# A change to a kernel

A Trainium2 kernel in raw Bass. Each change is traced through the code before it is run; then its result is given, and at the end why.

## The inputs

From the reference program:

~~~python
D_MODEL = 1024
BATCH = 1
SEQ = 512
DEPTH = 2
HEAD_DIM = 64
A_HEADS = 8
B_HEADS = 4
DILATED_CONFIGS = ((128, 1), (512, 4), (2048, 16))
MAX_WINDOW = 2048
Q_BLOCK = 128
A_WIDTH = A_HEADS * HEAD_DIM
B_QK_WIDTH = B_HEADS * 2 * HEAD_DIM
B_V_WIDTH = B_HEADS * 2 * HEAD_DIM
ATTN_IN = 3 * A_WIDTH + 2 * B_QK_WIDTH + B_V_WIDTH
ATTN_OUT = A_WIDTH + B_V_WIDTH
ATTN_SPLITS = (A_WIDTH, 2 * A_WIDTH, 3 * A_WIDTH, 3 * A_WIDTH + B_QK_WIDTH, 3 * A_WIDTH + 2 * B_QK_WIDTH)
LRU_WIDTH = D_MODEL
LRU_BLOCKS = 8
LRU_BLOCK_WIDTH = LRU_WIDTH // LRU_BLOCKS
LRU_C = 8.0
REC_CONV = 4
FFN_DIM = 3 * D_MODEL
FFN_CONV = 3
N_EVEN = (DEPTH + 1) // 2
N_ODD = DEPTH // 2
NORM_EPS = 1e-6
NEG_INF = -1e30
CHUNK = 64
A_HEADS_2 = 4
A_W = A_HEADS_2 * HEAD_DIM
A_LEFT_CHUNKS = 8
A_MAX_REL = 128
B_Q_LORA = 256
B_KV_LORA = 128
B_NOPE = 64
B_ROPE = 32
B_V = 64
ROPE_THETA = 10000.0
C_HEADS = 4
C_W = C_HEADS * HEAD_DIM
FORGET_BIAS_MEAN = 3.0
CONV_CH = 256
CONV_K = 31
N_BRANCH = 4
def setup_inputs(seed=0):
    out = dict(first_inputs(seed))
    for name, value in second_inputs(seed + 1).items():
        if name != "x":
            out[name + "_2"] = value
    return out
def setup_inputs(seed=0):
    import zlib
    import numpy as np
    out = dict(_drawn_inputs(seed))
    spreads = {}
    factors = {'a_q_norm': 8.0,
     'a_k_norm': 8.0,
     'b_q_norm': 3.624,
     'b_k_norm': 3.981,
     'b_sub_norm': 3.399,
     'b_lam_q1': 8.0,
     'rec_norm': 4.439,
     'rec_gate_a_b': 8.0,
     'rec_gate_x_b': 8.0,
     'ffn_conv_b': 4.51,
     'b_gate_2': 8.0,
     'rel_bias_2': 5.346,
     'g_q_lat_2': 8.0,
     'g_kv_lat_2': 8.0,
     'b_dw_2': 4.952,
     'g_conv_ln_2': 9.099,
     'b_conv_ln_2': 26.928,
     'b_forget_2': 34.472,
     'g_ffn_2': 2.755}
    for name, (base, spread) in spreads.items():
        noise = np.random.default_rng([zlib.crc32(name.encode()), seed]).standard_normal(out[name].shape)
        drawn = base * np.exp(spread * noise) if base else spread * noise
        out[name] = __import__('jax').numpy.asarray(drawn.astype(out[name].dtype))
    for name, factor in factors.items():
        out[name] = (out[name] * factor).astype(out[name].dtype)
    return out
~~~

## The kernel

This version passes the check below. Parts that the changes do not touch are left out, as marked.

~~~python
import math
from contextlib import ExitStack
import numpy as np
import concourse.bass as bass
from concourse import mybir
F32 = mybir.dt.float32
F32R = mybir.dt.float32r
I32 = mybir.dt.int32
ALU = mybir.AluOpType
ACT = mybir.ActivationFunctionType
P = 128
S = 512
# ... lines 13 to 24 left out
    def tick(self, *events, by=1):
        self.n += by
        for event in events:
            self.at[event] = self.n
        return self.sem, by
class Blank:
    def then_inc(self, sem, by):
        pass
    def wait_ge(self, sem, value):
        pass
# ... lines 35 to 41 left out
    def wait_ge(self, signal, event=None):
        value = signal.n if event is None else signal.at[event] if self.counted else signal.at.get(event, 0)
        if self.seen.get(signal, 0) < value:
            self.seen[signal] = value
            self.on.wait_ge(signal.sem, value)
# ... lines 47 to 88 left out
def program(nc, x_in, small_in, fixed_in, heads_in, rel_in, pos_in, out):
    lay, nsmall = small_layout()
    ctx = ExitStack()
    with ctx:
# ... lines 93 to 104 left out
        with nc.sbuf_tensor("att", [P, 32, S], F32) as att:
            pass
        hid = sb("hid", [P, 32, S], F32R)
# ... lines 108 to 114 left out
        tmp = sb("tmp", [P, 10, S])
# ... lines 116 to 122 left out
        banks = [ctx.enter_context(nc.psum_tensor(f"ps{i}", [P, S], F32)) for i in range(8)]
# ... lines 124 to 137 left out
        sp8, s1, s2, s3, s4 = (spb[:, i, :] for i in range(5))
# ... lines 139 to 158 left out
        low = signal("low")
# ... lines 160 to 165 left out
        taps = signal("taps")
        vec = signal("vec")
        step = signal("step")
# ... lines 169 to 171 left out
        def hi_lo(buf, k):
            return buf[:, 2 * k, :], buf[:, 2 * k + 1, :]
        xr = [hi_lo(xs, k) for k in range(8)]
# ... lines 175 to 190 left out
        def mat(name, layer, c0, kn=8, segs=None, lead=()):
            return [(name, (layer,) + lead, P * k, segs or [(c0, c0 + P)]) for k in range(kn)]
# ... lines 193 to 251 left out
        after = unit_steps(3)
# ... lines 253 to 255 left out
        for p, n, after in ((3, 3, unit_steps(4)), (4, 6, unit_steps(5)), (5, 10, vb_steps(0))):
# ... lines 257 to 264 left out
        after = unit_steps(7)
# ... lines 266 to 312 left out
        def first_slot(u):
            return [2 * u % 4, (2 * u + 1) % 4] if u < 4 else [u % 4]
        def blocks_of(u):
            return range(NB * u, NB * u + NB)
        tslots = [btab[:, 0, :], btab[:, 1, :], tmp[:, 8, :], tmp[:, 9, :]]
        def rel_table(k):
            return tmp[:, 1 + k, :]
        lat = [hi_lo(hid, 12 + n) for n in range(3)]
        uu = att[:, 22:24, :]
# ... lines 322 to 327 stand in the diff
            ring = {"banks": [5, 6, 7], "i": -1}
            def next_bank(key):
                ring["i"] = (ring["i"] + 1) % len(ring["banks"])
                bank_of[key] = ring["banks"][ring["i"]]
                return bank_of[key]
            def wait_bank(bank):
                if free[bank] is not None:
                    T.wait_ge(*free[bank])
            def linear(bank, group, specs, rhs, operand, k0=0, k1=None, between=None):
                k1 = len(specs) if k1 is None else k1
                for k in range(k0, k1):
                    key = (group, k)
                    if key not in place:
                        put(key, P, specs[k], (group, k0))
                    slab, at = place[key]
                    wh = w_hi[:, slab % NPAIR, at:at + P]
                    wl = w_lo[:, slab % NPAIR, at:at + P]
                    rh, rl = rhs[k]
                    T.wait_ge(w_low, slab)
                    operand(k)
                    if k == 0:
                        wait_bank(bank)
                    pe.matmul(banks[bank][:], wh, rh, start=(k == 0), stop=False)
                    pe.matmul(banks[bank][:], wh, rl, start=False, stop=False)
                    last = pe.matmul(banks[bank][:], wl, rh, start=False, stop=(k == len(specs) - 1))
                    done = ([group] if k == len(specs) - 1 else []) + ([("slab", slab)] if key in closes else [])
                    if done:
                        last.then_inc(*product.tick(*done))
                    if between:
                        between(k)
# ... lines 358 to 361 left out
            def x_chunk(m):
                return lambda k: T.wait_ge(low, ("x", m, k))
            def root(m):
                T.wait_ge(summed, (m, 7))
                T.wait_ge(ready, "ones")
                wait_bank(7)
                sum_over(7, ("root", m), one1024, [tmp[:, 0, :]])
                free[7] = (rooted, ("root", m))
            def root_by_token(m):
                T.wait_ge(inverse, ("root", m))
# ... lines 372 to 376 left out
            def values(group, specs, rhs, m, bank0):
                for k, spec in enumerate(specs):
# ... lines 379 to 386 left out
                    T.wait_ge(low, ("x", m, k))
# ... lines 388 to 442 left out
            def token_unit(key, j, bank, c0):
# ... lines 444 to 449 left out
                for k in range(4 * j, 4 * j + 4):
# ... lines 451 to 454 left out
                    T.wait_ge(low, ("x", 0, k))
# ... lines 456 to 503 left out
            def y_first(k):
                T.wait_ge(low, ("y", "first", k))
# ... lines 506 to 508 left out
            for what, a in steps0:
# ... lines 510 to 535 left out
                elif what == "submean":
# ... lines 537 to 540 left out
                    free[bk] = (rooted, ("sub", a))
                elif what == "out":
                    out_first(*a)
            for o in range(8):
                out_first(o, 0 if o == 6 else 7, 8)
                free[out_banks[o]] = (resid, ("attn", o))
            def square_sum(k):
                for c in [k - 1] if 0 < k < 7 else [6, 7] if k else []:
# ... lines 549 to 552 left out
                    t.then_inc(*mean.tick(*([("square", c)] + ([("root", 1)] if c == 7 else []))))
                if k == 7:
                    free[7] = (rooted, ("root", 1))
            def network(L, m):
                for part in range(2):
                    for c in range(12 * part, 12 * part + 12):
                        for half in range(2):
                            bank = (2 * c + half) % 6
                            first = c == 0 and half == 0
                            linear(bank, ("up", L, c, half), mat("ffn_w_up", L, P * (c + 24 * half)), xr, x_chunk(m),
                                   between=square_sum if first and m == 1 else None)
                            free[bank] = (taps, ("up", L, c, half))
                            if first and m != 1:
                                root(m)
                    for o in range(8):
                        bank = (0, 1, 2, 3)[o % 4]
                        linear(bank, ("down", L, part, o), mat("ffn_w_down", L, P * o, 24)[12 * part:12 * part + 12],
                               [hi_lo(hid, k) for k in range(12)],
# ... lines 571 to 607 stand in the diff
            network(1, 3)
            def hybrid(L):
                m = 4 + 2 * L
                va_segs = [(512, 768), (1696, 1952)]
                ring["i"] = -1
                at_slab["at"] = SLAB
                def plain(key, c0=0, segs=None):
                    bk = next_bank(key)
                    linear(bk, key, mat("w_in_2", L, c0, segs=segs), xr, x_chunk(m))
                    return bk
                def c_head(n, c0):
                    bk = plain(("c_head", L, n), c0)
                    free[bk] = (scaled, ("c_head", L, n))
                def gated(n, c):
                    b1, b2 = next_bank(("gate", L, n, c)), next_bank(("proj", L, n, c))
                    linear(b1, ("gate", L, n, c), mat("w_gate_2", L, 1024 * n + P * c), xr, x_chunk(m))
                    free[b1] = (act, ("gate", L, n, c))
                    linear(b2, ("proj", L, n, c), [("w_branch_2", (L, n), P * k, [(P * c, P * c + P)]) for k in range(2)],
                           [y[L, 2 * n], y[L, 2 * n + 1]], lambda k: T.wait_ge(low, ("y", L, 2 * n + k)))
                    free[b2] = (vec, ("gated", L, n, c))
                values(("va2", L), mat("w_in_2", L, 0, segs=va_segs), xr, m, 0)
                for b in range(NB):
                    free[b] = (moved if b % 2 else vec, ("va2", L, b))
                root(m)
                for what, a in steps2:
                    if what == "by_token":
                        root_by_token(m)
                    elif what == "latent":
                        bk = plain(("latent", L, a), (768, 896, 1024)[a])
                        free[bk] = (scaled, ("latent", L, a))
# ... lines 638 to 648 left out
                    elif what == "b_key":
# ... lines 650 to 653 left out
                        linear(bk, ("b_key", L, a), [("w_ukv_2", (L,), 0, [(128 * h, 128 * h + 64) for h in (2 * a, 2 * a + 1)])],
                               lat[2:3], lambda k: T.wait_ge(low, ("lat", L, 2)))
                        free[bk] = (vec, ("b_key", L, a))
                    elif what == "b_query":
                        q0 = 96 * a
                        bk = next_bank(("b_query", L, a))
                        linear(bk, ("b_query", L, a), [("w_uq_2", (L,), P * k, [(q0, q0 + 96), (q0 + 80, q0 + 96),
                                                                              (q0 + 64, q0 + 80)]) for k in range(2)],
                               lat[0:2], lambda k: T.wait_ge(low, ("lat", L, k)))
# ... lines 663 to 689 left out
                    elif what == "conv_mean":
                        T.wait_ge(taps, ("conv", L, 0, 30))
# ... lines 692 to 746 left out
                for o in range(8):
                    bank = (0, 1, 2, 3)[o % 4]
                    linear(bank, ("w_o", L, o), mat("w_o_2", L, P * o), [(hid[:, k, :], hid[:, 16 + k, :]) for k in range(8)],
                           lambda k: T.wait_ge(low, ("merged", L, k)))
                    free[bank] = (resid, ("w_o", L, o))
                for part in range(2):
# ... lines 753 to 758 left out
                    for o in range(8):
                        bank = (0, 1, 2, 3)[o % 4]
                        linear(bank, ("down2", L, part, o), mat("w_down_2", L, P * o, 32)[16 * part:16 * part + 16],
                               [hi_lo(hid, k) for k in range(16)],
                               lambda k: T.wait_ge(low, ("hid2", L, 16 * part + k)))
# ... lines 764 to 775 left out
            t.then_inc(*mean.tick(("root", 8)))
# ... lines 777 to 781 left out
        def scalar(A):
# ... lines 783 to 789 left out
            def weights(group, k0=0):
                for n in opens.get((group, k0), ()):
                    while high_done["n"] < min(n + NPAIR, NSLAB):
                        slab_high(high_done["n"])
                        high_done["n"] += 1
# ... lines 795 to 821 left out
            def root(m):
                A.wait_ge(mean, ("root", m))
                A.wait_ge(ready, "ones")
                if m > 1:
                    A.wait_ge(inverse, ("root", m - 1))
                ac.activation(tmp[:, 3, :], banks[7][:], ACT.Sqrt, bias=eps, scale=1.0).then_inc(*rooted.tick(("root", m)))
            def copy(dst, src, event, scale=1.0):
                ac.activation(dst, src, ACT.Copy, scale=scale).then_inc(*moved.tick(event))
            def take_high(dst, src, event):
                ac.activation(dst, src, ACT.Copy).then_inc(*high.tick(event))
# ... lines 832 to 865 left out
            def qk_root(p):
                A.wait_ge(vec, ("qk_mean", p))
                ac.activation(head_sum[p % 2], head_sum[p % 2], ACT.Sqrt).then_inc(*rooted.tick(("qk", p)))
# ... lines 869 to 880 left out
            ac.activation(le, banks[7][:, 0:2], ACT.Exp).then_inc(*act.tick("lam"))
            A.wait_ge(mean, "tokens")
            A.wait_ge(ready, "ones")
            ac.activation(rtok, banks[4][:, 0:NB], ACT.Sqrt, bias=eps, scale=1.0).then_inc(*rooted.tick("tokens"))
# ... lines 885 to 893 left out
            for what, a in steps0:
# ... lines 895 to 920 left out
                elif what == "submean":
                    A.wait_ge(mean, ("sub", a))
                    if a > 4:
                        A.wait_ge(low, ("y", "first", a - 1))
                    ac.activation(tmp[:, 2, :], banks[3][:], ACT.Sqrt, bias=eps,
                                  scale=1.0).then_inc(*rooted.tick(("sub", a)))
# ... lines 927 to 936 left out
            def softplus():
                A.wait_ge(vec, "softplus_in")
                ac.activation(s2, s2, ACT.Exp, scale=-1.0).then_inc(*act.tick("softplus"))
            def network(L, m):
                bc = lay["ffn_conv_b"][0] + 48 * L
                wc = lay["ffn_conv_w"][0] + 144 * L
                for part in range(2):
                    for c in range(12 * part, 12 * part + 12):
                        for half in range(2):
# ... lines 946 to 950 left out
                            if c >= 3:
                                A.wait_ge(low, ("hid", L, c - 3))
                            ac.activation(tmp[:, 4 + j % 6, :], banks[j % 6][:], ACT.Identity,
                                          bias=small[:, bc + ch:bc + ch + 1],
                                          scale=small[:, wc + 3 * ch + 2:wc + 3 * ch + 3]).then_inc(
                                *act.tick(("up", L, c, half)))
                        g = tmp[:, 4 + 2 * c % 6, :]
                        A.wait_ge(taps, ("up", L, c, 0))
                        ac.activation(g, g, ACT.Gelu_apprx_tanh).then_inc(*act.tick(("gelu", L, c)))
                        A.wait_ge(vec, ("hid", L, c))
                        if part:
                            A.wait_ge(product, ("down", L, 0, 7))
                        take_high(hi_lo(hid, c % 12)[0], g, ("hid", L, c))
# ... lines 964 to 975 left out
            def rec_gate(c):
                A.wait_ge(scaled, ("rec_g", c))
                ac.activation(att[:, c, :], banks[2 * (c % 2)][:], ACT.Gelu_apprx_tanh).then_inc(*act.tick(("rec_g", c)))
            def rec_in(c):
                A.wait_ge(scaled, ("rec_x", c))
                ac.activation(att[:, 8 + c, :], banks[2 * (c % 2) + 1][:], ACT.Identity, bias=col("rec_conv_b", c),
                              scale=col("rec_conv_w", 4 * c + 3)).then_inc(*act.tick(("rec_x", c)))
            def rec_high(c):
                A.wait_ge(taps, ("rec", c))
                take_high(hi_lo(hid, 8 + c % 2)[0], att[:, 8 + c, :], ("rec_x", c))
            def ring(c):
                return tuple(att[:, 20 + (3 * c + i) % 12, :] for i in range(3))
            def rec_1(c):
                e = ring(c)[0]
                A.wait_ge(product, ("rec_a", c))
                if c >= 4:
                    A.wait_ge(vec, ("rec_scan", c - 4))
                ac.activation(e, banks[4][:], ACT.Tanh, bias=hb[:, c:c + 1], scale=0.5).then_inc(*act.tick(("rec_a", c)))
                A.wait_ge(product, ("rec_i", c))
                ac.activation(banks[5][:], banks[5][:], ACT.Tanh, bias=hb[:, 8 + c:9 + c], scale=0.5).then_inc(
                    *act.tick(("rec_i", c)))
            def rec_t(c):
                e, t, gi = ring(c)
# ... lines 999 to 1065 stand in the diff
                if o:
                    square_chunk(3, o - 1)
            square_chunk(3, 7)
            network(1, 3)
            def hybrid(L):
                m = 4 + 2 * L
                def gated(n, c):
                    i = gate_seat[n, c]
                    weights(("gate", L, n, c))
                    weights(("proj", L, n, c))
# ... lines 1076 to 1078 left out
                    ac.activation(tmp[:, 6 + i % 2, :], banks[bank_of["gate", L, n, c]][:], ACT.Sigmoid,
                                  bias=col("b_gate", 32 * L + 8 * n + c)).then_inc(*act.tick(("gate", L, n, c)))
                weights(("va2", L))
                weights(("latent", L, 0))
                root(m)
                for what, a in steps2:
# ... lines 1085 to 1091 left out
                    elif what == "latent_norms":
                        for which in range(2):
                            A.wait_ge(mean, ("latent", L, which))
                            ac.activation(tmp[:, 4 + which, :], banks[bank_of["latent_norm", L, which]][:], ACT.Sqrt,
                                          bias=eps, scale=1.0).then_inc(*rooted.tick(("latent", L, which)))
                    elif what == "latent_parts":
                        for n in ((0, 1), (2,))[a]:
                            A.wait_ge(vec, ("lat", L, n))
                            take_high(lat[n][0], att[:, 8 + n, :], ("lat", L, n))
# ... lines 1101 to 1118 left out
                    elif what == "d_input":
                        c, half = a
                        weights(("d", L, c, half))
                        if half:
                            A.wait_ge(scaled, ("d", L, c))
                            ac.activation(tmp[:, 8 + c, :], banks[bank_of["d", L, c, 1]][:], ACT.Tanh, scale=0.5).then_inc(
# ... lines 1125 to 1135 left out
                    elif what == "conv_norm":
                        A.wait_ge(mean, ("conv_var", L))
                        ac.activation(tmp[:, 4, :], banks[0][:], ACT.Sqrt, bias=eps, scale=1.0).then_inc(
                            *rooted.tick(("conv", L)))
                    elif what == "conv_out":
                        for c in range(2):
                            A.wait_ge(vec, ("normed", L, c))
                            ac.activation(tmp[:, 8 + c, :], dcon[:, c, :], ACT.Silu, bias=col("b_conv_ln", 2 * L + c),
                                          scale=col("g_conv_ln", 2 * L + c)).then_inc(*act.tick(("silu", L, c)))
# ... lines 1145 to 1147 left out
                    elif what == "forget" and a == "f2":
                        A.wait_ge(vec, ("f1", L))
                        ac.activation(fgt[:, 2, :], fgt[:, 2, :], ACT.Exp, scale=-1.0).then_inc(*act.tick(("f2", L)))
                    elif what == "tap" and a[0] == 1 and a[1]:
# ... lines 1152 to 1156 left out
                        ac.activation(z, uu[:, c, 0:S - n], ACT.Copy, scale=col("w_dw", 62 * L + 31 * c + 30 - n)).then_inc(
# ... lines 1158 to 1195 left out
            A.wait_ge(mean, ("root", 8))
            ac.activation(rtok, banks[7][:, 0:NB], ACT.Sqrt, bias=eps, scale=1.0).then_inc(*rooted.tick(("root", 8)))
# ... lines 1198 to 1202 left out
        def vector(V):
            ve = V.on
            def chain(t):
                t.then_inc(*step.tick())
            def take_low(pair, src, event):
                V.wait_ge(high, event)
                ve.tensor_tensor(pair[1], src, pair[0].bitcast(F32), ALU.subtract).then_inc(*low.tick(event))
            def chunk(m, c):
# ... lines 1211 to 1220 left out
                if gname:
                    V.wait_ge(high, ("x", m, c))
                    ve.scalar_tensor_tensor(out=lo, in0=hT[:, c, :], scalar=col(gname, g0 + c), in1=hi.bitcast(F32),
                                            op0=ALU.mult, op1=ALU.subtract).then_inc(*low.tick(("x", m, c)))
                if c and m != 1 and (m, c) != (8, 7):
                    if mine:
                        V.wait_ge(step)
# ... lines 1228 to 1233 left out
                    ve.tensor_tensor(tmp[:, 0, :], tmp[:, 0, :], tmp[:, 1 + c % 2, :], ALU.add).then_inc(
                        *summed.tick((m, c)))
            def residuals(at, group, m, name=None):
                for o in range(8):
# ... lines 1238 to 1241 left out
                    ve.tensor_tensor(hT[:, o, :], banks[at[o]][:], hT[:, o, :], ALU.add).then_inc(
# ... lines 1243 to 1249 left out
            def root(m):
                V.wait_ge(rooted, ("root", m))
                ve.reciprocal(rt[:], tmp[:, 3, :]).then_inc(*inverse.tick(("root", m)))
            def scale(bank, group, m, event):
                V.wait_ge(product, group)
                V.wait_ge(inverse, ("root", m))
                ve.tensor_tensor(banks[bank][:], banks[bank][:], rt[:], ALU.mult).then_inc(*scaled.tick(event))
# ... lines 1257 to 1329 left out
            V.wait_ge(step)
            ve.tensor_scalar(lam, lam, 0.2, None, ALU.subtract).then_inc(*vec.tick("lam"))
            def qk(p, i, j):
# ... lines 1333 to 1337 left out
                ve.tensor_reduce(out=head_sum[p % 2][:, 8 * i:8 * i + 8], in_=tmp[:, 4 + i, :].rearrange("p (h e) -> p h e", e=64),
                                 op=ALU.add, axis=mybir.AxisListType.X).then_inc(*summed.tick(("qk", p, i)))
                if i:
# ... lines 1341 to 1343 left out
                    ve.scalar_tensor_tensor(out=s_, in0=s_, scalar=1.0 / 64, in1=etok.unsqueeze(2).to_broadcast([P, NB, 4]),
                                            op0=ALU.mult, op1=ALU.add).then_inc(*vec.tick(("qk_mean", p)))
            def qk_norm(p):
# ... lines 1347 to 1349 left out
                V.wait_ge(step)
# ... lines 1351 to 1365 left out
            ve.tensor_scalar(etok, banks[4][:, 0:NB], EPS, EPS, ALU.add, ALU.mult).then_inc(*vec.tick("etok"))
# ... lines 1367 to 1376 left out
            for what, a in steps0:
# ... lines 1378 to 1405 left out
                elif what == "subnorm":
                    b = tmp[:, 2, :]
                    chain(ve.reciprocal(b[:, 256:S], b[:, 256:S]))
                    V.wait_ge(step)
# ... lines 1410 to 1414 left out
            def log1p_exp_neg(dst, e_in, x2, r):
                chain(ve.tensor_scalar(r, e_in, 2.0, None, ALU.add))
                V.wait_ge(step)
                chain(ve.reciprocal(r, r))
                V.wait_ge(step)
                chain(ve.tensor_tensor(r, e_in, r, ALU.mult))
                V.wait_ge(step)
                chain(ve.tensor_tensor(x2, r, r, ALU.mult))
                V.wait_ge(step)
                chain(ve.tensor_scalar(dst, x2, LOG1P[8], None, ALU.mult))
                for k in range(7, 0, -1):
                    V.wait_ge(step)
                    chain(ve.scalar_tensor_tensor(out=dst, in0=dst, scalar=LOG1P[k], in1=x2, op0=ALU.add, op1=ALU.mult))
                V.wait_ge(step)
                chain(ve.scalar_tensor_tensor(out=dst, in0=dst, scalar=LOG1P[0], in1=r, op0=ALU.add, op1=ALU.mult))
                V.wait_ge(step)
            def softplus():
# ... lines 1432 to 1434 left out
                V.wait_ge(step)
                ve.tensor_tensor(s2, apar, s1, ALU.max).then_inc(*vec.tick("softplus_in"))
# ... lines 1437 to 1439 left out
                V.wait_ge(step)
                ga0, gx0 = lay["rec_gate_a_b"][0], lay["rec_gate_x_b"][0]
                chain(ve.tensor_scalar(sp8, sp8, 2.0, None, ALU.mult))
                V.wait_ge(step)
# ... lines 1444 to 1446 left out
            def angles():
# ... lines 1448 to 1452 left out
                V.wait_ge(step)
                chain(ve.tensor_scalar(ang, kk, ropec[r64, 0:1], None, ALU.mult))
                V.wait_ge(step)
                chain(ve.tensor_scalar(kk, ang, 1.0 / (2 * math.pi), ropec[r64, 1:2], ALU.mult, ALU.add))
                V.wait_ge(step)
                chain(ve.tensor_scalar(kk, kk, 12582912.0, None, ALU.add))
                V.wait_ge(step)
# ... lines 1460 to 1464 left out
                for cc in (c1, c2, c3):
                    V.wait_ge(step)
                    chain(ve.scalar_tensor_tensor(out=ang, in0=kk, scalar=-cc, in1=ang, op0=ALU.mult, op1=ALU.add))
                V.wait_ge(step)
                chain(ve.tensor_scalar(ang, ang, ropec[r64, 2:3], 3.1415925, ALU.add, ALU.min))
                V.wait_ge(step)
                ve.tensor_scalar(ang, ang, -3.1415925, None, ALU.max).then_inc(*vec.tick("angles"))
            def network(L, m):
                wc = lay["ffn_conv_w"][0] + 144 * L
                for part in range(2):
                    for c in range(12 * part, 12 * part + 12):
                        for half in range(2):
                            ch, j = c + 24 * half, 2 * c + half
                            if c == 0 and half == 0:
                                root(m)
                            scale(j % 6, ("up", L, c, half), m, ("up", L, c, half))
                            b, ps = tmp[:, 4 + j % 6, :], banks[j % 6]
                            V.wait_ge(act, ("up", L, c, half))
                            chain(ve.scalar_tensor_tensor(
                                out=b[:, 1:S], in0=ps[:, 0:S - 1], scalar=small[:, wc + 3 * ch + 1:wc + 3 * ch + 2],
                                in1=b[:, 1:S], op0=ALU.mult, op1=ALU.add))
                            V.wait_ge(step)
                            ve.scalar_tensor_tensor(
                                out=b[:, 2:S], in0=ps[:, 0:S - 2], scalar=small[:, wc + 3 * ch:wc + 3 * ch + 1],
                                in1=b[:, 2:S], op0=ALU.mult, op1=ALU.add).then_inc(*taps.tick(("up", L, c, half)))
                        g, v = tmp[:, 4 + 2 * c % 6, :], tmp[:, 4 + (2 * c + 1) % 6, :]
                        V.wait_ge(act, ("gelu", L, c))
                        V.wait_ge(taps, ("up", L, c, 1))
                        ve.tensor_tensor(g, g, v, ALU.mult).then_inc(*vec.tick(("hid", L, c)))
                        take_low(hi_lo(hid, c % 12), g, ("hid", L, c))
                    if L == 0 and part == 0:
                        softplus()
                    if L == 1 and part == 0:
# ... lines 1498 to 1507 stand in the diff
                                                  in1=xc[:, n:S], op0=ALU.mult, op1=ALU.add))
# ... lines 1509 to 1519 stand in the diff
                V.wait_ge(act, ("rec_i", c))
# ... lines 1521 to 1572 stand in the diff
                m = 4 + 2 * L
                def c_head(n):
                    V.wait_ge(product, ("c_head", L, n))
                    V.wait_ge(inverse, ("root", m))
                    ve.scalar_tensor_tensor(out=att[:, n, :], in0=banks[bank_of["c_head", L, n]][:],
                                            scalar=-0.125 if n % 4 < 2 else 1.0, in1=rt[:], op0=ALU.mult,
                                            op1=ALU.mult).then_inc(*scaled.tick(("c_head", L, n)))
                def rotate(bank, dst, i):
                    a, b = tmp[64:96, 4 + 2 * (i % 2), :], tmp[64:96, 5 + 2 * (i % 2), :]
                    V.wait_ge(act, "rope")
                    ve.tensor_tensor(a, banks[bank][96:128, :], rp[96:128, :], ALU.mult)
                    chain(ve.tensor_tensor(b, banks[bank][64:96, :], rp[64:96, :], ALU.mult))
                    V.wait_ge(step)
                    return ve.tensor_tensor(dst, a, b, ALU.add)
                def gated(n, c):
                    g, acc = tmp[:, 6 + gate_seat[n, c] % 2, :], att[:, 8 + c, :]
                    scale(bank_of["gate", L, n, c], ("gate", L, n, c), m, ("gate", L, n, c))
# ... lines 1590 to 1592 left out
                    if n:
# ... lines 1594 to 1596 left out
                        ve.tensor_tensor(acc, acc, g, ALU.add).then_inc(*vec.tick(("gated_sum", L, n, c)))
                    else:
                        t.then_inc(*vec.tick(("gated", L, n, c), ("gated_sum", L, n, c)))
                root(m)
# ... lines 1601 to 1604 left out
                for what, a in steps2:
# ... lines 1606 to 1609 left out
                    elif what == "latent":
                        V.wait_ge(product, ("latent", L, a))
                        V.wait_ge(inverse, ("root", m))
                        ve.tensor_tensor(att[:, 8 + a, :], banks[bank_of["latent", L, a]][:], rt[:], ALU.mult).then_inc(
                            *scaled.tick(("latent", L, a)))
                    elif what == "latent_parts":
# ... lines 1616 to 1620 left out
                        V.wait_ge(step)
# ... lines 1622 to 1627 left out
                    elif what == "rope":
# ... lines 1629 to 1631 left out
                        ve.tensor_scalar(fx, banks[bk][0:4, :], b_forget, None, ALU.add).then_inc(*vec.tick(("forget", L)))
# ... lines 1633 to 1646 left out
                    elif what == "d_input":
                        c, half = a
                        if half:
# ... lines 1650 to 1652 left out
                            ve.scalar_tensor_tensor(out=uu[:, c, :], in0=tmp[:, 8 + c, :], scalar=1.0,
                                                    in1=banks[bank_of["d", L, c, 0]][:], op0=ALU.add, op1=ALU.mult).then_inc(
# ... lines 1655 to 1669 left out
                    elif what == "conv_norm":
# ... lines 1671 to 1673 left out
                        for c in range(2):
                            V.wait_ge(step)
# ... lines 1676 to 1680 left out
                    elif what == "forget":
# ... lines 1682 to 1687 left out
                        elif a == "f1":
                            V.wait_ge(step)
# ... lines 1690 to 1696 left out
                        elif a == "sums":
# ... lines 1698 to 1700 left out
                            V.wait_ge(step)
                            chain(ve.tensor_copy(sums[0], b))
                            V.wait_ge(step)
                            ve.tensor_tensor(sums[1], b, sums[0].bitcast(F32), ALU.subtract).then_inc(*vec.tick(("sums", L)))
                    elif what == "tap":
                        c, n = a
                        w = col("w_dw", 62 * L + 31 * c + 30 - n)
                        if n == 0:
                            V.wait_ge(vec, ("u", L, c))
                            V.wait_ge(product, ("b_values", L, 1))
                            ve.tensor_scalar(dcon[:, c, :], uu[:, c, :], w, col("b_dw", 2 * L + c), ALU.mult, ALU.add).then_inc(
                                *taps.tick(("conv", L, c, 0)))
                        elif c == 0:
                            V.wait_ge(taps, ("conv", L, 0, n - 1))
                            ve.scalar_tensor_tensor(out=dcon[:, 0, n:S], in0=uu[:, 0, 0:S - n], scalar=w, in1=dcon[:, 0, n:S],
                                                    op0=ALU.mult, op1=ALU.add).then_inc(*taps.tick(("conv", L, 0, n)))
                    elif what == "score":
                        u = a // NB
                        if u < 2:
                            if a % NB == 0:
                                for k in range(2):
# ... lines 1722 to 1724 left out
                                    ve.scalar_tensor_tensor(out=rel_table(k), in0=tslots[k][:, ::-1], scalar=-1.0,
                                                            in1=m_chunk, op0=ALU.mult, op1=ALU.add).then_inc(
# ... lines 1727 to 1743 left out
                for part in range(2):
                    for c in range(16 * part, 16 * part + 16):
# ... lines 1746 to 1749 left out
                        V.wait_ge(inverse, ("root", m))
                        if c >= 6:
                            V.wait_ge(low, ("hid2", L, c - 6))
# ... lines 1753 to 1759 left out
            V.wait_ge(rooted, ("root", 8))
            chain(ve.reciprocal(rtok, rtok))
            V.wait_ge(step)
            V.wait_ge(inverse, ("root", 7))
# ... lines 1764 to 1770 left out
        def gpsimd(G):
# ... lines 1772 to 1777 left out
            def weights(group, k0=0):
                for n in opens.get((group, k0), ()):
                    while low_done["n"] < min(n + NPAIR, NSLAB):
                        slab_low(low_done["n"])
                        low_done["n"] += 1
            def through(group):
                while low_done["n"] < min(place[group, 0][0] + NPAIR, NSLAB):
                    slab_low(low_done["n"])
                    low_done["n"] += 1
            def rec_3(c):
                q = tmp[:, 4 + c % 4, :]
                G.wait_ge(vec, ("rec_scan", c))
                G.wait_ge(act, ("rec_g", c))
                gp.tensor_tensor(q, att[:, 8 + c, :], att[:, c, :], ALU.mult).then_inc(*pool.tick(("rec_h", c)))
            def rec_4(c):
                q = tmp[:, 4 + c % 4, :]
                G.wait_ge(high, ("rec_y", c))
                gp.tensor_tensor(hid[:, 8 + c, :], q, hid[:, c, :].bitcast(F32), ALU.subtract).then_inc(
# ... lines 1796 to 1833 stand in the diff
                for what, a in steps2:
                    if what == "latent":
                        weights(("latent", L, a))
                    elif what == "d_input":
                        weights(("d", L) + a)
                    elif what == "rope":
                        weights(("rope", L))
                    elif what == "b_values":
                        weights(("b_values", L))
                    elif what in ("b_key", "b_query", "c_head"):
# ... lines 1844 to 1847 left out
                    elif what == "tap" and a[0] == 1 and a[1]:
# ... lines 1849 to 1852 left out
                        else:
                            G.wait_ge(taps, ("conv", L, 1, 0))
                        gp.tensor_tensor(dcon[:, 1, n:S], dcon[:, 1, n:S], att[:, 30 + n % 2, 0:S - n], ALU.add).then_inc(
# ... lines 1856 to 1859 left out
        def sync(Y):
# ... lines 1861 to 1866 left out
            def until(group, k0=0):
                if (group, k0) in opens:
# ... lines 1869 to 2017 left out
    weights = np.zeros((NSLAB, P, SLAB), np.float32)
    for i, at, width, (name, lead, k0, segs) in pieces:
# ... lines 2020 to 2031 left out
~~~

## The check

Each version is built for the chip and then run in the instruction-level simulator with its race detector on. The run must end, and the outputs must be finite and agree with the reference within bounds. A version can fail by a data race, a semaphore race, a deadlock, NaN or inf, wrong values, a read of memory that it has not written, or a refusal by the build. The simulator fills memory that was never written with NaN and refuses most reads of bytes that still belong to an earlier tile.

## Change 1, to the kernel above

~~~diff
--- before.py
+++ after.py
@@ -322,6 +322,7 @@
         sums = [tmp[0:4, 5, :].bitcast(F32R), tmp[0:4, 4, :].bitcast(F32R)]
         dcon = att[:, 28:30, :]
         rows = scratch.rearrange("h (p c) -> (h p) c", c=16)
+        rec_order = (0, 1, 3, 4, 5, 2)
         def tensor(T):
             pe = T.on
             free = [None] * 8
@@ -571,37 +572,43 @@
                                lambda k: T.wait_ge(low, ("hid", L, 12 * part + k)))
                         free[bank] = (resid, ("down", L, part, o))
             network(0, 1)
-            def rec_0(c):
-                bg, bx = 2 * (c % 2), 2 * (c % 2) + 1
-                linear(bg, ("rec_g", c), mat("rec_w_in", 0, P * c), xr, x_chunk(2))
-                free[bg] = (act, ("rec_g", c))
-                if c == 0:
-                    root(2)
-                linear(bx, ("rec_x", c), mat("rec_w_in", 0, 1024 + P * c), xr, x_chunk(2))
-                free[bx] = (taps, ("rec", c))
+            def rec_x(c):
+                bank = 2 * (c % 2) + 1
+                linear(bank, ("rec_x", c), mat("rec_w_in", 0, 1024 + P * c), xr, x_chunk(2))
+                free[bank] = (taps, ("rec", c))
+            def rec_g(c):
+                bank = 2 * (c % 2)
+                linear(bank, ("rec_g", c), mat("rec_w_in", 0, P * c), xr, x_chunk(2))
+                free[bank] = (act, ("rec_g", c))
             def rec_1(c):
                 pair = hi_lo(hid, 8 + c % 2)
                 for bank, name, gate in ((4, "rec_a", "rec_gate_a_w"), (5, "rec_i", "rec_gate_x_w")):
                     linear(bank, (name, c), [(gate, (0, c), 0, [(0, P)])], [pair], lambda k: T.wait_ge(low, ("rec_x", c)))
                 free[4], free[5] = (act, ("rec_a", c)), (vec, ("rec_g", c))
+            def y_rec(k):
+                if k < 6:
+                    T.wait_ge(pool, ("rec_y", k))
+                else:
+                    T.wait_ge(low, ("rec_y", k))
             def rec_out(o, k0, k1):
                 linear(o, ("rec_out", o), mat("rec_w_out", 0, P * o),
-                       [(hid[:, c, :], hid[:, 8 + c, :]) for c in range(8)],
-                       lambda k: T.wait_ge(pool, ("rec_y", k)), k0, k1)
+                       [(hid[:, c, :], hid[:, 8 + c, :]) for c in range(8)], y_rec, k0, k1)
             for c in range(8):
-                rec_0(c)
-                if c:
+                rec_x(c)
+                if c == 0:
+                    root(2)
+                else:
                     rec_1(c - 1)
-            for o in range(2):
-                rec_out(o, 0, 3)
-            rec_1(7)
-            for o in range(2, 6):
-                rec_out(o, 0, 3)
-            for k in range(3, 6):
-                for o in range(6):
+                rec_g(c)
+            for c in (6, 7):
+                free[c] = (low, ("rec_y", c))
+            for o in rec_order:
+                rec_out(o, 0, 4)
+                if o == 0:
+                    rec_1(7)
+            for k in (4, 5):
+                for o in rec_order:
                     rec_out(o, k, k + 1)
-            for c in (6, 7):
-                free[c] = (vec, ("rec_scan", c))
             for o in range(8):
                 rec_out(o, 6 if o < 6 else 0, 8)
                 free[o] = (resid, ("rec", o))
@@ -999,67 +1006,75 @@
                 A.wait_ge(vec, "softplus")
                 A.wait_ge(act, ("rec_a", c))
                 ac.activation(t, e, ACT.Tanh, bias=sp8[:, c:c + 1], scale=sp8[:, c:c + 1]).then_inc(*act.tick(("rec_t", c)))
-            def rec_2(tiles):
-                for c in tiles:
-                    e = ring(c)[0]
-                    A.wait_ge(act, ("rec_t", c))
-                    ac.activation(e, e, ACT.Exp, bias=s1[:, c:c + 1], scale=s1[:, c:c + 1]).then_inc(*act.tick(("rec_e", c)))
-                for c in tiles:
-                    if c >= 2:
-                        A.wait_ge(vec, ("rec_v" if c < 6 else "rec_scan", c - 2))
-                    ac.activation(banks[6 + c % 2][:], ring(c)[1], ACT.Sqrt, scale=0.25).then_inc(*act.tick(("rec_u", c)))
+            def rec_exp(c):
+                e = ring(c)[0]
+                A.wait_ge(act, ("rec_t", c))
+                ac.activation(e, e, ACT.Exp, bias=s1[:, c:c + 1], scale=s1[:, c:c + 1]).then_inc(*act.tick(("rec_e", c)))
+            def rec_root(c):
+                if c >= 2:
+                    A.wait_ge(vec, ("rec_scan", c - 2))
+                ac.activation(banks[6 + c % 2][:], ring(c)[1], ACT.Sqrt, scale=0.25).then_inc(*act.tick(("rec_u", c)))
             def rec_4(c):
-                A.wait_ge(pool, ("rec_h", c))
-                take_high(hid[:, c, :], tmp[:, 4 + c % 4, :], ("rec_y", c))
-            roots_of = {3: (0, 1), 5: (2, 3), 7: (4, 5)}
+                if c < 6:
+                    A.wait_ge(pool, ("rec_h", c))
+                    take_high(hid[:, c, :], tmp[:, 4 + c % 4, :], ("rec_y", c))
+                else:
+                    A.wait_ge(vec, ("rec_h", c))
+                    take_high(hid[:, c, :], banks[c][:], ("rec_y", c))
             def rec_decay(c):
                 t = ring(c)[1]
                 A.wait_ge(vec, ("rec_1e", c))
                 ac.activation(t, t, ACT.Identity, bias=ones[:, 3, 0:1], scale=-1.0).then_inc(*act.tick(("rec_decay", c)))
             for c in range(8):
-                weights(("rec_g", c))
+                batch = (c - 3, c - 2) if c in (3, 5, 7) else ()
+                if c == 7 or c in (2, 4, 6):
+                    rec_gate(c - 1)
+                for b in batch:
+                    rec_exp(b)
+                weights(("rec_x", c))
                 if c == 0:
                     root(2)
-                rec_2(roots_of.get(c, ()))
-                if c >= 5:
-                    rec_4(c - 5)
-                weights(("rec_x", c))
-                if c < 7:
-                    rec_gate(c)
+                for b in batch:
+                    rec_root(b)
+                if c in (1, 3, 5):
+                    rec_gate(c - 1)
+                if c in (4, 6):
+                    rec_4(c - 4)
                 if c:
                     weights(("rec_a", c - 1))
                     weights(("rec_i", c - 1))
                 rec_in(c)
-                if c == 7:
-                    rec_gate(7)
                 if c:
                     rec_1(c - 1)
-                if 0 < c < 7:
                     rec_t(c - 1)
                 rec_high(c)
-            rec_t(6)
-            rec_decay(4)
-            rec_4(3)
-            for o in range(2):
-                weights(("rec_out", o))
+                weights(("rec_g", c))
+                if c in (4, 6):
+                    rec_4(c - 3)
+            rec_exp(6)
+            weights(("rec_out", 0))
             weights(("rec_a", 7))
             weights(("rec_i", 7))
             rec_1(7)
+            weights(("rec_out", 1))
             rec_t(7)
-            rec_2((6, 7))
+            rec_exp(7)
+            weights(("rec_out", 3))
+            rec_4(4)
+            rec_root(6)
+            rec_root(7)
             rec_decay(6)
-            rec_4(4)
-            for o in range(2, 6):
-                weights(("rec_out", o))
+            rec_decay(7)
+            weights(("rec_out", 4))
+            rec_gate(7)
+            weights(("rec_out", 5))
             rec_4(5)
-            rec_decay(7)
-            for o in range(6):
-                weights(("rec_out", o), 3)
+            weights(("rec_out", 2))
             rec_4(6)
-            for o in range(6):
+            for o in rec_order:
                 weights(("rec_out", o), 4)
             rec_4(7)
-            for o in range(6):
+            for o in rec_order:
                 weights(("rec_out", o), 5)
             for o in range(8):
                 weights(("rec_out", o), 6 if o < 6 else 0)
@@ -1498,10 +1513,8 @@
                         angles()
                     residuals((0, 1, 2, 3) * 2, ("down", L, part), m + 1 if part else None)
             network(0, 1)
-            def rec_0(c):
-                bx = 2 * (c % 2) + 1
-                xc, ps = att[:, 8 + c, :], banks[bx]
-                scale(bx, ("rec_x", c), 2, ("rec_x", c))
+            def rec_taps(c):
+                xc, ps = att[:, 8 + c, :], banks[2 * (c % 2) + 1]
                 V.wait_ge(act, ("rec_x", c))
                 for n in (1, 2):
                     chain(ve.scalar_tensor_tensor(out=xc[:, n:S], in0=ps[:, 0:S - n], scalar=col("rec_conv_w", 4 * c + 3 - n),
@@ -1509,11 +1522,10 @@
                     V.wait_ge(step)
                 ve.scalar_tensor_tensor(out=xc[:, 3:S], in0=ps[:, 0:S - 3], scalar=col("rec_conv_w", 4 * c),
                                         in1=xc[:, 3:S], op0=ALU.mult, op1=ALU.add).then_inc(*taps.tick(("rec", c)))
+            def rec_low(c):
                 if c >= 2:
                     V.wait_ge(product, ("rec_i", c - 2))
-                if c == 7:
-                    rec_1(6)
-                take_low(hi_lo(hid, 8 + c % 2), xc, ("rec_x", c))
+                take_low(hi_lo(hid, 8 + c % 2), att[:, 8 + c, :], ("rec_x", c))
             def ring(c):
                 return tuple(att[:, 20 + (3 * c + i) % 12, :] for i in range(3))
             def rec_1(c):
@@ -1521,52 +1533,62 @@
                 V.wait_ge(taps, ("rec", c))
                 ve.scalar_tensor_tensor(out=ring(c)[2], in0=banks[5][:], scalar=1.0, in1=att[:, 8 + c, :], op0=ALU.add,
                                         op1=ALU.mult).then_inc(*vec.tick(("rec_g", c)))
-            def rec_3(c):
+            def rec_2(c):
                 e, t, gi = ring(c)
                 V.wait_ge(act, ("rec_u", c))
-                V.wait_ge(vec, ("rec_g", c))
-                ve.tensor_tensor(gi, gi, banks[6 + c % 2][:], ALU.mult).then_inc(*vec.tick(("rec_v", c)))
-                chain(ve.scalar_tensor_tensor(out=t, in0=e, scalar=1.0, in1=t, op0=ALU.add, op1=ALU.mult))
-                V.wait_ge(vec, ("rec_v", c))
-                ve.scalar_tensor_tensor(out=gi, in0=e, scalar=1.0, in1=gi, op0=ALU.add, op1=ALU.mult).then_inc(
-                    *vec.tick(("rec_w", c)))
-                V.wait_ge(step)
-                chain(ve.tensor_scalar(t, t, -1.0, 1.0, ALU.mult, ALU.add))
-                V.wait_ge(vec, ("rec_w", c))
-                V.wait_ge(step)
-                ve.tensor_tensor_scan(att[:, 8 + c, :], t, gi, 0.0, ALU.mult, ALU.add).then_inc(*vec.tick(("rec_scan", c)))
-            def rec_last(c):
+                ve.scalar_tensor_tensor(out=t, in0=e, scalar=1.0, in1=t, op0=ALU.add, op1=ALU.mult).then_inc(
+                    *vec.tick(("rec_1e", c)))
+            def rec_3(c):
                 e, t, gi = ring(c)
                 u = banks[6 + c % 2][:]
                 V.wait_ge(act, ("rec_u", c))
-                ve.scalar_tensor_tensor(out=t, in0=e, scalar=1.0, in1=t, op0=ALU.add, op1=ALU.mult).then_inc(
-                    *vec.tick(("rec_1e", c)))
                 V.wait_ge(vec, ("rec_g", c))
                 ve.tensor_tensor(u, gi, u, ALU.mult).then_inc(*vec.tick(("rec_v", c)))
+                if c < 6:
+                    V.wait_ge(vec, ("rec_1e", c))
+                    ve.tensor_scalar(t, t, -1.0, 1.0, ALU.mult, ALU.add).then_inc(*vec.tick(("rec_decay", c)))
                 V.wait_ge(vec, ("rec_v", c))
                 ve.scalar_tensor_tensor(out=u, in0=e, scalar=1.0, in1=u, op0=ALU.add, op1=ALU.mult).then_inc(
                     *vec.tick(("rec_w", c)))
-                if c == 5:
-                    V.wait_ge(vec, ("rec_1e", c))
-                    ve.tensor_scalar(t, t, -1.0, 1.0, ALU.mult, ALU.add).then_inc(*vec.tick(("rec_decay", c)))
+                if c < 6:
                     V.wait_ge(vec, ("rec_decay", c))
                 else:
                     V.wait_ge(act, ("rec_decay", c))
                 V.wait_ge(vec, ("rec_w", c))
-                ve.tensor_tensor_scan(att[:, 8 + c, :], t, u, 0.0, ALU.mult, ALU.add).then_inc(*vec.tick(("rec_scan", c)))
+                ve.tensor_tensor_scan(att[:, 8 + c, :] if c < 6 else u, t, u, 0.0, ALU.mult, ALU.add).then_inc(
+                    *vec.tick(("rec_scan", c)))
+            def rec_y(c):
+                V.wait_ge(vec, ("rec_scan", c))
+                V.wait_ge(act, ("rec_g", c))
+                ve.tensor_tensor(banks[c][:], banks[c][:], att[:, c, :], ALU.mult).then_inc(*vec.tick(("rec_h", c)))
+            def rec_y_low(c):
+                take_low((hid[:, c, :], hid[:, 8 + c, :]), banks[c][:], ("rec_y", c))
+            root(2)
             for c in range(8):
-                if c == 0:
-                    root(2)
-                if c >= 4:
-                    rec_3(c - 4)
+                if c in (4, 6):
+                    rec_2(c - 3)
+                    rec_3(c - 3)
+                scale(2 * (c % 2) + 1, ("rec_x", c), 2, ("rec_x", c))
+                if c in (3, 5, 7):
+                    rec_2(c - 3)
+                rec_taps(c)
+                if c:
+                    rec_1(c - 1)
+                rec_low(c)
+                if c in (3, 5, 7):
+                    rec_3(c - 3)
                 scale(2 * (c % 2), ("rec_g", c), 2, ("rec_g", c))
-                rec_0(c)
-                if 0 < c < 7:
-                    rec_1(c - 1)
-            rec_last(4)
+            rec_2(5)
             rec_1(7)
-            for c in range(5, 8):
-                rec_last(c)
+            rec_3(5)
+            rec_2(6)
+            rec_2(7)
+            rec_3(6)
+            rec_y(6)
+            rec_3(7)
+            rec_y(7)
+            rec_y_low(6)
+            rec_y_low(7)
             residuals(range(8), ("rec_out",), 3, ("rec",))
             network(1, 3)
             def hybrid(L):
@@ -1796,38 +1818,36 @@
                     *pool.tick(("rec_y", c)))
             G.wait_ge(w_low, 0)
             low_done["n"] += 1
-            through(("rec_g", 0))
+            through(("rec_x", 0))
             for c in range(8):
-                weights(("rec_g", c))
-                if c >= 5:
-                    rec_4(c - 5)
-                if c >= 4:
+                if c in (4, 6):
                     rec_3(c - 4)
                 weights(("rec_x", c))
+                if c in (4, 6):
+                    rec_4(c - 4)
                 if c:
                     weights(("rec_a", c - 1))
                     weights(("rec_i", c - 1))
-            rec_4(3)
-            rec_3(4)
-            for o in range(2):
-                weights(("rec_out", o))
+                if c in (4, 6):
+                    rec_3(c - 3)
+                weights(("rec_g", c))
+                if c in (4, 6):
+                    rec_4(c - 3)
+            weights(("rec_out", 0))
             weights(("rec_a", 7))
             weights(("rec_i", 7))
+            rec_3(4)
+            weights(("rec_out", 1))
+            weights(("rec_out", 3))
             rec_4(4)
+            weights(("rec_out", 4))
             rec_3(5)
-            for o in range(2, 6):
-                weights(("rec_out", o))
+            weights(("rec_out", 5))
             rec_4(5)
-            rec_3(6)
-            for o in range(6):
-                weights(("rec_out", o), 3)
-            rec_4(6)
-            rec_3(7)
-            for o in range(6):
-                weights(("rec_out", o), 4)
-            rec_4(7)
-            for o in range(6):
-                weights(("rec_out", o), 5)
+            weights(("rec_out", 2))
+            for k in (4, 5):
+                for o in rec_order:
+                    weights(("rec_out", o), k)
             for L in range(2):
                 through(("va2", L))
                 weights(("va2", L))
~~~

### Trace

1. The hunks in diff order, without judgement.
- Shared: `rec_order = (0, 1, 3, 4, 5, 2)`.
- PE: `rec_0` becomes `rec_x` (banks 1/3) and `rec_g` (banks 0/2), run as x(c), rec_1(c-1), g(c). `rec_out` runs k 0..3, then 4, 5, then 6..7. `y_rec` waits `pool` for k<6 and `low` for k=6,7. `free[6]`, `free[7]` become `(low, ("rec_y", c))`.
- Scalar: `rec_2` becomes `rec_exp` and `rec_root`; gates and `rec_4` move; tiles 6,7 take their high part from banks 6,7.
- Vector: `rec_0`, `rec_3`, `rec_last` become `rec_taps`, `rec_low`, `rec_2`, `rec_3`, `rec_y`, `rec_y_low`. Scans 6,7 stay in PSUM.
- GpSimd: `rec_3`/`rec_4` only for c 0..5, and a new weight order.

2. Do the weight calls still follow the PE order? `linear` records `(group, k0)` with each put. PE order is rec_x(c), rec_a(c-1), rec_i(c-1), rec_g(c), then rec_out 0, rec_a 7, rec_i 7, rec_out 1, 3, 4, 5, 2, then k0=4, k0=5, then 6 or 0. Scalar calls `weights` in that sequence, including `weights(("rec_out", o), 4)` over `rec_order`. GpSimd does likewise through k0=5, and `through(("va2", L))` picks up the rest. The new k0 of 4 replaces 3 on both. The sync queue's body is left out.

3. First trips, c=0. PE: x(0) in bank 1, `root(2)` in bank 7, g(0) in bank 0. Scalar: weights, `root(2)`, `rec_in(0)` (waits `scaled rec_x 0`), `rec_high(0)` (waits `taps`), weights g. Vector: `root(2)`, scale bank 1, taps, `rec_low(0)` (waits `high`), scale bank 0. Each wait points to something earlier on its partner, so no cycle. PE root needs `tmp[:, 0, :]` and `summed (2,7)`, neither dependent on x(0).

4. Does any vector tile lose a stage? `rec_2`/`rec_3`: c=3→0, c=4→1, c=5→2, c=6→3, c=7→4, tail 5, 6, 7. `rec_1(c-1)` runs for c=1..7 and `rec_1(7)` in the tail. Scalar exp/root batches are (0,1) at 3, (2,3) at 5, (4,5) at 7, then 6 and 7. Gates: 0 at c=1, 1 at 2, 2 at 3, 3 at 4, 4 at 5, 5 at 6, 6 at 7, 7 in the tail. All complete.

5. Middle trip: can c=3 and c=4 block? Scalar at 3 runs exp(0), exp(1), whose `rec_t` events came at trips 1 and 2, then roots 0 and 1 before `rec_in(3)`. Vector scales x(3), `rec_2(0)` waits `rec_u 0`, then `rec_taps(3)`, then rec_3(0). At 4, scalar `rec_4(0)` waits `pool rec_h 0`; GpSimd `rec_3(0)` precedes its own weights for x(4) and needs scan 0 (vector trip 3) and gate 0. Scalar `rec_4(1)` waits GpSimd `rec_3(1)`, which needs scan 1 at the start of vector trip 4, and that needs `rec_u 1` from scalar trip 3. GpSimd reaches it after weights whose high halves scalar produced earlier. No cycle. Trip 6 repeats this with tiles 2 and 3: scan 2 ends vector trip 5, scan 3 opens trip 6.

6. Ring reuse: `20 + (3*c + i) % 12` repeats after four tiles. Scalar `rec_1(4)` at trip 5 waits `rec_scan 0`, finished at vector trip 3. Tiles 5, 6, 7 wait scans 1, 2, 3 from trips 4, 5, 6. Vector writes gi of tile 4 only after `act rec_i 4`, which follows that same scalar wait. Closed for e, t and gi.

7. Banks 6 and 7 as u. `rec_root(c)` waits `("rec_scan", c - 2)`, the last vector access of that bank for c-2 ≤ 5, since scans 0..5 write `att`. Vector `rec_3` waits `rec_u` before touching u. Bank 7's root read by scalar precedes `rec_root(1)` on the same queue and its result fed the whole stage. Scalar and vector on different banks may run together by the Trainium skill's PSUM page, and on the same bank these waits separate them.

8. Is t raced by the split? `rec_root` reads t, and `rec_2` overwrites t after `rec_u`. For c<6 `V.wait_ge(vec, ("rec_1e", c))` guards the in-place 1-t, and the scan waits `("rec_decay", c)`. For 6 and 7 scalar `rec_decay` waits `vec rec_1e` and the vector scan waits `act rec_decay`. `rec_2` reads e too: exp(c) is issued before root(c), and both count on `act`, so `rec_u` covers it. The Trainium skill's Vector page warns that same-engine read-after-write needs a semaphore; rec_v→rec_w→scan→rec_y each carry one.

9. New operands: the scan writes `u` with in1 `u`, elementwise in place, fp32 in PSUM, with t in SBUF. `rec_y` reads one PSUM bank and one SBUF tile. `take_low` reads bank c and `hid[:, c]`. Each has a single PSUM tensor input, and the PSUM writes are fp32, as the PSUM page allows. `6 + c % 2` equals c for 6 and 7, so `banks[c]` names the right bank.

10. Tail hand-over for 6 and 7. Vector rec_h 6 → scalar `rec_4(6)` writes `hid[:, 6]`, ticks `high` → `rec_y_low(6)` writes `hid[:, 14]`, ticks `low` → PE k=6. That `low` also implies both bank readers are done, so `free[6]` is adequate for rec_out(6) at `wait_bank`; likewise 7. rec_y(7) waits `act rec_g 7`; scalar `rec_gate(7)` comes after `rec_decay(7)`, needing only `rec_1e 7`, which vector `rec_2(7)` ticks before rec_3(6).

11. Tail deadlock? PE rec_out(0, k 0..3) precedes rec_1(7) and needs `pool rec_y 3`, given in GpSimd trip 6 after scalar `rec_4(3)`; bank 0 needs gate 6 at scalar trip 7. Then banks 1 and 3 need taps 6 and 7; bank 4 `act rec_a 7`; bank 5 `vec rec_g 7`, before which vector needs `rec_u 5` from scalar trip 7 and `act rec_i 7`; bank 2, issued last, needs gate 7. Scalar `rec_root(7)` waits scan 5, reached after vector rec_1(7), which needs `act rec_i 7`, already issued by scalar. `rec_4(4)` waits GpSimd `rec_3(4)`, needing scan 4 from vector trip 7; `rec_4(5)` waits rec_3(5), placed after weights for rec_out 4. GpSimd's `rec_4(4)` stands before those weights and waits scalar `rec_4(4)`, issued before them too. No cycle.

12. Input pair in `hid` 16..19: vector waits `product rec_i c-2`; scalar waited for it within `rec_1(c-2)`, a trip earlier than `rec_high(c)`. GpSimd `tmp[:, 4 + c % 4, :]`: rec_3(4) follows rec_4(0), which waited `high rec_y 0`. The next network's `tmp` writes come after PE products that waited `pool rec_y 5`.

13. Values: k=0 starts and k=7 stops each bank, once each and in ascending k, with no other group in that bank. The arithmetic of decay, root and scan is unchanged; only places differ.

14. Nothing printed fails. The riskiest new access is PE overwriting banks 6 and 7 after scalar and vector read them, closed by `free[c] = (low, ("rec_y", c))`. What remains is the unprinted slab and sync code. The forecast is a pass.

Verdict before the run: it passes the check (chance of passing: 85 in 100).

### Result

The version passed the check. It also gave the right result on a Trainium2 chip.

## Why change 1 passed

A near version failed with a data race:

~~~text
RaceCondition: Single-core race (core 0)
WRITE(att) without proper synchronization with prior op READ(att) which is Activation instruction #427, but this WRITE is only synchronized with Activation instructions through #424.
Prior Instruction I-2061 : ACT Activation out=[dt.float32@ps6_set:[[512, 128], [1, 512]]] in=[dt.float32@att_set+10752:[[16384, 128], [1, 512]], 0, 0.25, 0] func=ActivationFunctionType.Sqrt  update:S[act]++1
[cut]
~~~

From that version to this one:

~~~diff
--- before.py
+++ after.py
@@ -1536,5 +1536,5 @@
             def rec_2(c):
                 e, t, gi = ring(c)
-                V.wait_ge(act, ("rec_e", c))
+                V.wait_ge(act, ("rec_u", c))
                 ve.scalar_tensor_tensor(out=t, in0=e, scalar=1.0, in1=t, op0=ALU.add, op1=ALU.mult).then_inc(
                     *vec.tick(("rec_1e", c)))
~~~

The easiest place to break is the early overwrite of `t` in the vector engine's new `rec_2`. `rec_root` reads `ring(c)[1]`, which is `t`, and ticks `rec_u`; `rec_exp` ticks `rec_e` earlier and, of the ring, touches only `e`. The line that keeps `rec_2` right is `V.wait_ge(act, ("rec_u", c))`: the square root has then finished reading `t`, and `rec_exp`, issued before it on the same in-order queue, has written `e`.

The near version waited for `rec_e` there. Its message names the prior read as a `Sqrt` into `ps6` from `att` at 10752. 10752 / 512 is slot 21, which is `ring(0)[1]` and also `ring(4)[1]`, and both use bank 6; tile 0 is likely, as it comes first. The message as shown does not print the unprotected `att` write, but the one line that differs guards the `out=t` of `rec_2`, and the repair of that line passed. It was synchronized only through Activation #424, while the read is #427: the batch issues both exponentials before the roots, so `rec_e` comes too early.

On the vector engine, the kernel before the change wrote `t` only after `V.wait_ge(act, ("rec_u", c))` in `rec_3` and `rec_last`. The rule comes from the message and the code: a write to bytes another engine reads must wait for an event at or after that read.

The trace in hindsight. The forecast was right. Step 8 decided it: "`rec_root` reads t, and `rec_2` overwrites t after `rec_u`" is the exact ordering that the near version lacked. Step 7 covers the bank side, with `rec_root(c)` waiting for `("rec_scan", c - 2)`.

No step that the forecast rests on is false. Step 2's "The new k0 of 4 replaces 3 on both" is inexact: the old code already used k0 of 3, 4 and 5, and the change drops 3. The batches (0,1), (2,3), (4,5), the ring period of four tiles and the low slot `hid[:, 14]` recount correctly. Step 14 ranked the PE reuse of banks 6 and 7 above the reuse of t, yet step 8 had closed the latter.

Step 2 left the sync queue's body open, and step 14 left the slab code open. The pass settles both for this version.

To carry over. When a stage is split so that one engine overwrites a buffer in place earlier than before, check that its wait names the event of the last reader on the other engine, and not an earlier event of the same tile on that engine's queue.
